# HGRN2 gate computation of the second layer in product form, with new issue-order edges around the GELU, branch-A merge and output projection

A Trainium2 kernel in Tile, reviewed for correctness before it was run.

## The reference

~~~python
import jax
import jax.numpy as jnp
from jax import lax
import numpy as np
D_MODEL = 1024
BATCH = 1
SEQ = 512
DEPTH = 2
A_HEADS = 4
A_KDIM = 128
A_VDIM = 128
A_CHUNK = 64
B_GROUPS = 4
B_GDIM = 128
B_CHUNK = 128
C_QHEADS = 8
C_KVHEADS = 2
C_HDIM = 64
C_WINDOW = 128
C_BLOCK = 128
ROPE_THETA = 500000.0
ROPE_DIM = C_HDIM // 4
N_BRANCH = 3
D_FF = 4 * D_MODEL
EPS = 1e-6
A_KW = A_HEADS * A_KDIM
A_VW = A_HEADS * A_VDIM
B_W = B_GROUPS * B_GDIM
C_QW = C_QHEADS * C_HDIM
C_KVW = C_KVHEADS * C_HDIM
BRANCH_W = A_VW
SPLIT_SIZES = (A_KW, A_VW, A_KW, A_KW, A_VW, B_W, B_W, C_QW, C_KVW, C_KVW, N_BRANCH * D_MODEL)
D_IN = sum(SPLIT_SIZES)
kernel_name = 'hybrid_hgrn2_gmlp_swa_encoder'
def rms_norm(x, w):
    xf = x.astype(jnp.float32)
    y = xf * lax.rsqrt(jnp.mean(xf * xf, axis=-1, keepdims=True) + EPS)
    return (y * w.astype(jnp.float32)).astype(x.dtype)
def layer_norm(x):
    xf = x.astype(jnp.float32)
    xc = xf - jnp.mean(xf, axis=-1, keepdims=True)
    return (xc * lax.rsqrt(jnp.mean(xc * xc, axis=-1, keepdims=True) + EPS)).astype(x.dtype)
def partial_rope(t, pos):
    half = ROPE_DIM // 2
    inv = ROPE_THETA ** (-jnp.arange(half, dtype=jnp.float32) * (2.0 / ROPE_DIM))
    ang = pos[:, None] * inv[None, :]
    cos = jnp.cos(ang)[None, :, None, :]
    sin = jnp.sin(ang)[None, :, None, :]
    tf = t[..., :ROPE_DIM].astype(jnp.float32)
    t1, t2 = tf[..., :half], tf[..., half:]
    rot = jnp.concatenate([t1 * cos - t2 * sin, t2 * cos + t1 * sin], axis=-1)
    return jnp.concatenate([rot.astype(t.dtype), t[..., ROPE_DIM:]], axis=-1)
def window_attention(q, k, v, sink):
    bsz, s_len = q.shape[0], q.shape[1]
    nb = s_len // C_BLOCK
    grp = C_QHEADS // C_KVHEADS
    qb = q.reshape(bsz, nb, C_BLOCK, C_KVHEADS, grp, C_HDIM)
    pad = ((0, 0), (C_BLOCK, C_BLOCK), (0, 0), (0, 0))
    def band(t):
        tp = jnp.pad(t, pad).reshape(bsz, nb + 2, C_BLOCK, C_KVHEADS, C_HDIM)
        return jnp.concatenate([tp[:, :-2], tp[:, 1:-1], tp[:, 2:]], axis=2)
    kb, vb = band(k), band(v)
    scores = jnp.einsum('bnqhgd,bnkhd->bnhgqk', qb, kb).astype(jnp.float32) * (C_HDIM ** -0.5)
    blk = jnp.arange(nb)[:, None, None]
    qpos = blk * C_BLOCK + jnp.arange(C_BLOCK)[None, :, None]
    kpos = (blk - 1) * C_BLOCK + jnp.arange(3 * C_BLOCK)[None, None, :]
    mask = (jnp.abs(qpos - kpos) <= C_WINDOW) & (kpos >= 0) & (kpos < s_len)
    scores = jnp.where(mask[None, :, None, None], scores, -jnp.inf)
    sink_l = sink.astype(jnp.float32).reshape(C_KVHEADS, grp)[None, None, :, :, None, None]
    m = jnp.maximum(jnp.max(scores, axis=-1, keepdims=True), sink_l)
    p = jnp.exp(scores - m)
    p = p / (jnp.sum(p, axis=-1, keepdims=True) + jnp.exp(sink_l - m))
    o = jnp.einsum('bnhgqk,bnkhd->bnqhgd', p.astype(v.dtype), vb)
    return o.reshape(bsz, s_len, C_QW)
def hgrn2_gate(z, lb):
    zf = z.astype(jnp.float32)
    log_f = jnp.logaddexp(jnp.log(lb), jnp.log1p(-lb) + jax.nn.log_sigmoid(zf))
    key = (1.0 - lb) * jax.nn.sigmoid(-zf)
    return log_f, key
def gated_linear_scan(q, k, v, log_f):
    n, s_len = q.shape[0], q.shape[1]
    nc = s_len // A_CHUNK
    def to_chunks(t):
        return t.reshape(n, nc, A_CHUNK, A_HEADS, t.shape[-1]).transpose(1, 0, 3, 2, 4)
    qc, kc, vc = to_chunks(q), to_chunks(k), to_chunks(v)
    bc = jnp.cumsum(to_chunks(log_f), axis=3)
    tri = jnp.tril(jnp.ones((A_CHUNK, A_CHUNK), dtype=bool))
    def step(state, inp):
        qt, kt, vt, bt = inp
        b_last = bt[:, :, -1:, :]
        o_inter = jnp.einsum('nhck,nhkv->nhcv', qt * jnp.exp(bt), state)
        diff = bt[:, :, :, None, :] - bt[:, :, None, :, :]
        decay = jnp.exp(jnp.where(tri[:, :, None], diff, -jnp.inf))
        attn = jnp.einsum('nhtk,nhsk,nhtsk->nhts', qt, kt, decay)
        o_intra = jnp.einsum('nhts,nhsv->nhtv', attn, vt)
        state = jnp.exp(b_last[:, :, 0, :])[..., None] * state + jnp.einsum(
            'nhsk,nhsv->nhkv', kt * jnp.exp(b_last - bt), vt)
        return state, o_inter + o_intra
    state0 = jnp.zeros((n, A_HEADS, A_KDIM, A_VDIM), jnp.float32)
    _, o = lax.scan(step, state0, (qc, kc, vc, bc))
    return o.transpose(1, 0, 3, 2, 4).reshape(n, s_len, A_HEADS, A_VDIM)
def hgrn2_bidirectional(q, i, zf_fwd, zf_bwd, lb):
    bsz, s_len = q.shape[0], q.shape[1]
    shp = (bsz, s_len, A_HEADS, A_KDIM)
    qf = q.astype(jnp.float32).reshape(shp)
    vf = i.astype(jnp.float32).reshape(bsz, s_len, A_HEADS, A_VDIM)
    lf_f, k_f = hgrn2_gate(zf_fwd.reshape(shp), lb[0])
    lf_b, k_b = hgrn2_gate(zf_bwd.reshape(shp), lb[1])
    def flip(t):
        return t[:, ::-1]
    o = gated_linear_scan(
        jnp.concatenate([qf, flip(qf)], axis=0),
        jnp.concatenate([k_f, flip(k_b)], axis=0),
        jnp.concatenate([vf, flip(vf)], axis=0),
        jnp.concatenate([lf_f, flip(lf_b)], axis=0))
    return o[:bsz] + flip(o[bsz:])
def spatial_gating(u, v, w_s, b_s):
    bsz, s_len = u.shape[0], u.shape[1]
    nb = s_len // B_CHUNK
    vn = layer_norm(v).reshape(bsz, nb, B_CHUNK, B_GROUPS, B_GDIM)
    mixed = jnp.einsum('bnpgc,gqp->bnqgc', vn, w_s) + b_s.T[None, None, :, :, None]
    return u * mixed.reshape(bsz, s_len, B_W)
def setup_inputs(seed: int = 0) -> dict:
    key = jax.random.key(seed)
    ks = jax.random.split(key, 14)
    f32 = jnp.float32
    def nrm(k, shape, scale):
        return jax.random.normal(k, shape, f32) * scale
    return {
        'x': nrm(ks[0], (BATCH, SEQ, D_MODEL), 1.0),
        'w_in': nrm(ks[1], (DEPTH, D_MODEL, D_IN), D_MODEL ** -0.5),
        'ln1': 1.0 + nrm(ks[2], (DEPTH, D_MODEL), 0.02),
        'lb_logits': nrm(ks[3], (DEPTH, 2, A_KW), 0.5),
        'a_norm': 1.0 + nrm(ks[4], (DEPTH, A_VDIM), 0.02),
        'w_s': nrm(ks[5], (DEPTH, B_GROUPS, B_CHUNK, B_CHUNK), B_CHUNK ** -0.5),
        'b_s': 1.0 + nrm(ks[6], (DEPTH, B_GROUPS, B_CHUNK), 0.1),
        'sink': nrm(ks[7], (DEPTH, C_QHEADS), 0.5),
        'w_br': nrm(ks[8], (DEPTH, N_BRANCH, BRANCH_W, D_MODEL), BRANCH_W ** -0.5),
        'w_out': nrm(ks[9], (DEPTH, D_MODEL, D_MODEL), D_MODEL ** -0.5),
        'ln2': 1.0 + nrm(ks[10], (DEPTH, D_MODEL), 0.02),
        'w_up': nrm(ks[11], (DEPTH, D_MODEL, D_FF), D_MODEL ** -0.5),
        'w_down': nrm(ks[12], (DEPTH, D_FF, D_MODEL), D_FF ** -0.5),
        'final_norm': 1.0 + nrm(ks[13], (D_MODEL,), 0.02),
    }
def reference(x, w_in, ln1, lb_logits, a_norm, w_s, b_s, sink, w_br, w_out, ln2, w_up, w_down, final_norm):
    bsz, s_len = x.shape[0], x.shape[1]
    pos = jnp.arange(s_len, dtype=jnp.float32)
    p = jax.nn.softmax(lb_logits.astype(jnp.float32), axis=0)
    cum = jnp.cumsum(p, axis=0)
    lower = (cum - cum[0:1]).reshape(DEPTH, 2, A_HEADS, A_KDIM)
    offsets = np.cumsum(SPLIT_SIZES)[:-1].tolist()
    for l in range(DEPTH):
        xn = rms_norm(x, ln1[l])
        z = xn @ w_in[l]
        a_q, a_i, a_ff, a_fb, a_g, b_u, b_v, c_q, c_k, c_v, gz = jnp.split(z, offsets, axis=-1)
        o_a = hgrn2_bidirectional(a_q, a_i, a_ff, a_fb, lower[l])
        y_a = (rms_norm(o_a, a_norm[l]) * jax.nn.silu(a_g.astype(jnp.float32).reshape(o_a.shape)))
        y_a = y_a.astype(x.dtype).reshape(bsz, s_len, A_VW)
        y_b = spatial_gating(jax.nn.gelu(b_u), jax.nn.gelu(b_v), w_s[l], b_s[l])
        qh = partial_rope(c_q.reshape(bsz, s_len, C_QHEADS, C_HDIM), pos)
        kh = partial_rope(c_k.reshape(bsz, s_len, C_KVHEADS, C_HDIM), pos)
        vh = c_v.reshape(bsz, s_len, C_KVHEADS, C_HDIM)
        y_c = window_attention(qh, kh, vh, sink[l])
        gates = jax.nn.sigmoid(gz.reshape(bsz, s_len, N_BRANCH, D_MODEL))
        merged = (gates[:, :, 0] * (y_a @ w_br[l, 0])
                  + gates[:, :, 1] * (y_b @ w_br[l, 1])
                  + gates[:, :, 2] * (y_c @ w_br[l, 2]))
        x = x + merged @ w_out[l]
        hn = rms_norm(x, ln2[l])
        x = x + jnp.square(jax.nn.relu(hn @ w_up[l])) @ w_down[l]
    return rms_norm(x, final_norm)
_drawn_inputs = setup_inputs
def setup_inputs(seed=0):
    import zlib
    import numpy as np
    out = dict(_drawn_inputs(seed))
    spreads = {}
    factors = {}
    for name, (base, spread) in spreads.items():
        noise = np.random.default_rng([zlib.crc32(name.encode()), seed]).standard_normal(out[name].shape)
        drawn = base * np.exp(spread * noise) if base else spread * noise
        out[name] = jnp.asarray(drawn.astype(out[name].dtype))
    for name, factor in factors.items():
        out[name] = (out[name] * factor).astype(out[name].dtype)
    return out
~~~

## The kernel before

This version passed the check below.

Parts that the change does not touch are left out, as marked.

~~~python
import contextlib
import math
import numpy as np
import concourse.bass as bass
from concourse import mybir
F32 = mybir.dt.float32
F32R = mybir.dt.float32r
U8 = mybir.dt.uint8
AF = mybir.ActivationFunctionType
ALU = mybir.AluOpType
P = 128
S = 512
D = 1024
KT = D // P
DEPTH = 2
NH = 4
EPS = 1e-6
CW = 1024
GA = 0.044715
GC = 0.7978845608028654
NEG = -3.0e38
LEVELS = [1, 2, 4, 8, 16, 32, 64]
A_Q, A_I, A_FF, A_FB, A_G, B_U, B_V = [i * 512 for i in range(7)]
C_Q, C_K, C_V, G_Z = 3584, 4096, 4224, 4352
def ap_of(t, off, dims):
    return bass.AP(tensor=t.tensor, offset=t.offset + off, ap=[t.ap[0]] + dims)
def _chunk_keys():
# ... lines 28 to 44 left out
CHUNK = {k: i for i, k in enumerate(_chunk_keys())}
def trunk(tc, x0v, xT, xt, ws, fnb, bsb, snk, wst, rope, cmask, amask, ident, out):
# ... lines 47 to 49 left out
    def pool(**kw):
        p = tc.tile_pool(**kw)
# ... lines 52 to 58 left out
    SLOTS = {"x": 16, "l": 8, "l2": 4, "tv": 8, "rb": 1, "jk": 1,
# ... lines 60 to 64 left out
    HOME = {t: p for p, ts in {"G": ("xs", "zt"), "Y1": ("yh",), "br": ("q", "a", "ao", "g", "ch"), "Y2": ("yi", "th", "mg"), "mlp": ("h",)}.items() for t in ts}
    part = {}
    BANKS = {"m": 2, "a": 2, "c": 2, "s": 2}
    GROUPS = (("m", "m", "c", "c"), ("a", "a", "s", "s"))
    WR, WB, NZ, NCT, NSM, NQ = 2, 3, 3, 4, 3, 10
# ... lines 70 to 72 left out
    def T(tag, name, dt=F32):
        where = part[HOME[tag]] if tag in HOME else sb
        return where.tile([P, S], dt, tag=tag, bufs=SLOTS[tag], name=nm(name))
# ... lines 76 to 81 left out
    def Z4(name):
        z4[:] = [sb.tile([P, 4, S], F32, tag="z4", bufs=1, name=nm(name)), 0]
# ... lines 84 to 87 left out
    def Z2(name):
        return part["br"].tile([P, 2, S], F32, tag="z2", bufs=NZ, name=nm(name))
    def SM(tag, w):
        return pad.tile([P, w], F32, tag="sm_" + tag, bufs=4 if tag == "lb" else NSM, name=nm(tag))
    def CT(name):
        return part["br"].tile([P, 3 * P], F32, tag="ct", bufs=NCT, name=nm(name))
    def KD(name):
        return part["br"].tile([P, 3 * P], F32, tag="kd", bufs=3, name=nm(name))
    def PT(tag, name):
        return ps.tile([P, S], F32, tag="p_" + tag, bufs=BANKS[tag], name=nm(name))
# ... lines 98 to 108 left out
    def const(src, shape, dt=F32, name=None, q=nc.sync):
        t = cst.tile(shape, dt, name=name)
# ... lines 111 to 118 left out
    for _ in range(10):
        nc.tensor.matmul(wp.rearrange("p (a b) -> p a b", a=4), warm, ap_of(warm, 0, [[0, 4], [1, P]]), start=True, stop=True)
    ones_t = cst.tile([P, 1], F32, name="ones_t")
    nc.vector.memset(ones_t, 1.0)
    onep_t = cst.tile([P, 1], F32, name="onep_t")
    nc.vector.memset(onep_t, 1.0)
    mhalf_t = cst.tile([P, 4], F32, name="mhalf_t")
    nc.vector.memset(mhalf_t, -0.5)
    pad_t = pad.tile([P, 120], F32, name="pad_t")
# ... lines 128 to 137 left out
    def wload(*key):
        if key in ready:
            return ready.pop(key)
        with hp():
            raw = sb.tile([P, CW], F32, tag="wr", bufs=WR, name=nm("wr"))
            with tc.issue_after(last_u[0].ins) if key[:3] == (0, "f", 1) else contextlib.nullcontext():
                last_w[0] = nc.sync.dma_start(raw, ws[CHUNK[key]])
            return wsplit(raw)
    def uload(*key):
        raw = []
        for i in range(10):
            t = part["wq"].tile([P, CW], F32, tag="wq", bufs=NQ, name=nm("wq"))
            if i < 8:
                with hp():
                    d = nc.sync.dma_start(t, ws[CHUNK[key + (i // 2, i % 2)]])
                    if key == (0, "un", 0):
                        last_u[0] = d
            raw.append(t)
        return [raw[2 * q:2 * q + 2] for q in range(5)]
    def whl():
        return (sb.tile([P, CW], F32R, tag="wh", bufs=WB, name=nm("wh")),
                sb.tile([P, CW], F32R, tag="wl", bufs=WB, name=nm("wl")))
    def wsplit(raw):
        hi, lo = whl()
        nc.scalar.copy(hi, raw)
        nc.vector.tensor_tensor(lo, raw, hi.bitcast(F32), ALU.subtract)
        return hi, lo
    def mm3(pt, whi, wlo, xhi, xlo, first, last):
        nc.tensor.matmul(pt, whi, xhi, start=first, stop=False)
        nc.tensor.matmul(pt, whi, xlo, start=False, stop=False)
        return nc.tensor.matmul(pt, wlo, xhi, start=False, stop=last)
    def proj_part(xs, pt, w, ks):
        hi, lo = w
        for k in ks:
            c = slice(k * P, (k + 1) * P)
            i = mm3(pt, hi[:, c], lo[:, c], xs[k][0], xs[k][1], k == 0, k == KT - 1)
        return i
    def proj(xs, name, *key, bank="m"):
        return proj_w(xs, name, wload(*key), bank=bank)
    def proj_w(xs, name, w, koff=0, bank="m"):
        hi, lo = w
        pt = PT(bank, name)
        for k, x in enumerate(xs):
            c = slice((koff + k) * P, (koff + k + 1) * P)
            mm3(pt, hi[:, c], lo[:, c], x[0], x[1], k == 0, k == len(xs) - 1)
        return pt
    def proj_four(xs, name, *key):
        pts = [PT(tag, name) for tag in ("m", "m", "a", "a")]
        for i in range(4):
            hi, lo = wload(*key, i)
            for k2 in range(2):
                k = 2 * i + k2
                for f in range(4):
                    c = slice(k2 * S + f * P, k2 * S + (f + 1) * P)
                    mm3(pts[f], hi[:, c], lo[:, c], xs[k][0], xs[k][1], k == 0, k == KT - 1)
        return pts
    def proj_tok(xs, name, key, group, mid=None):
        pts = [PT(tag, name) for tag in GROUPS[group]]
        nk = len(xs)
        for i in range(nk // 2):
            if mid and i == nk // 4:
                mid()
            hi, lo = wload(*key, i)
            for k2 in range(2):
                k = 2 * i + k2
                c = slice(k2 * S, (k2 + 1) * S)
                for t in range(4):
                    tt = slice(t * P, (t + 1) * P)
                    xh, xl = xs[k][0][:, tt], xs[k][1][:, tt]
                    nc.tensor.matmul(pts[t], xh, hi[:, c], start=k == 0, stop=False)
                    nc.tensor.matmul(pts[t], xl, hi[:, c], start=False, stop=False)
                    nc.tensor.matmul(pts[t], xh, lo[:, c], start=False, stop=k == nk - 1)
        return pts
    def split(src, hi, lo, scale=None):
        if scale is None:
            nc.scalar.copy(hi, src)
            return nc.vector.tensor_tensor(lo, src, hi.bitcast(F32), ALU.subtract)
        else:
            nc.scalar.activation(hi, src, AF.Copy, scale=scale)
            return nc.vector.scalar_tensor_tensor(lo, src, scale, hi.bitcast(F32), ALU.mult, ALU.subtract)
    def rstd_c(pt, n):
        w = pt.shape[1]
        t = SM("ms", 4)[:, 0:w]
        nc.vector.tensor_scalar(t, pt, 1.0 / n, EPS, ALU.mult, ALU.add)
        r = SM("rs", 4)[:, 0:w]
        nc.gpsimd.tensor_tensor(r, t, mhalf_t[:, 0:w], ALU.pow)
        return r
    def bcast(c):
        pt = PT("s", "bc")
        for j in range(4):
            nc.tensor.matmul(pt[:, j * P:(j + 1) * P], ap_of(c, j, [[0, P]]), id_t, start=True, stop=True)
        return pt
    class Norm:
        pass
    def norm_feat(l, xf, xrows):
        n = Norm()
        n.xs, n.xf = [], xf
        n.xs.append(x0_first)
        for k in range(1, KT):
            hi, lo = T("x", "xh", F32R), T("x", "xl", F32R)
            split(xf[k], hi, lo, ln_ap("ln1", l, k))
            n.xs.append((hi, lo))
        ss = SM("ss8", 8)
        for j, x in enumerate(xrows):
            nc.scalar.activation(T("jk", "jk"), x, AF.Square, accum_out=ss[:, j:j + 1])
        for k in range(KT):
            nc.scalar.activation(xf[k], xf[k], AF.Copy, scale=ln_ap("ln1", l, k))
        s = SM("s4", 4)
        with tc.high_priority():
            nc.vector.tensor_tensor(s, ap_of(ss, 0, [[2, 4]]), ap_of(ss, 1, [[2, 4]]), ALU.add)
            n.rc = rstd_c(s, D)
        return n
    def norm_tok(which, l, xr, keep, unit=1.0):
        n = Norm()
        n.xs, n.xf = [None] * KT, [None] * KT
        n.ss = SM("ss8", 8)
        def add(t, fl):
            j = T("jk", "jk")
# ... lines 256 to 286 left out
    HT = 2 * P
    def two(pr, i):
        return tuple(x[:, i * HT:(i + 1) * HT] for x in pr)
    def left_first(new, u):
        p1 = new().rearrange("p (a b) -> p a b", a=2)
        split(u[:, 0:HT], p1[:, 0], p1[:, 1])
        sb_ = part["wq"].tile([P, 2, HT], F32, tag="sf", bufs=2, name=nm("sf"))
        i = nc.vector.tensor_tensor(sb_[:, 0], u[:, 0:HT], u[:, HT:], ALU.subtract)
        return {"i": i, 1: (p1[:, 0], p1[:, 1]), "u": u, "s": sb_}
    def left_second(new, h, v):
        V = nc.vector
# ... lines 298 to 303 left out
    def left_sums(new, h, u, v, sb_=None):
        V = nc.vector
        a11, a21, a12, a22 = u[:, 0:HT], u[:, HT:], v[:, 0:HT], v[:, HT:]
        if sb_ is None:
            sb_ = part["wq"].tile([P, 2, HT], F32, tag="sf", bufs=2, name=nm("sf"))
            V.tensor_tensor(sb_[:, 0], a11, a21, ALU.subtract)
        sa = part["wq"].tile([P, 2, HT], F32, tag="sf", bufs=2, name=nm("sf"))
# ... lines 311 to 313 left out
        split(sa.rearrange("p a b -> p (a b)"), *a_)
        V.scalar_tensor_tensor(sb_[:, 1], a12, -1.0, sa[:, 1], ALU.mult, ALU.subtract)
        b_ = (new(), new())
        split(sb_.rearrange("p a b -> p (a b)"), *b_)
        h.update({5: two(a_, 0), 6: two(a_, 1), 7: two(b_, 0), 3: two(b_, 1)})
    def left_x(n):
        res = []
        for k in range(4):
            h = {1: two(n.xs[k], 0), 2: two(n.xs[k + 4], 0), 4: two(n.xs[k + 4], 1)}
            left_sums(lambda: T("xs", "xs", F32R), h, n.xf[k], n.xf[k + 4])
            res.append(h)
        return res
    def early_sums(raw):
        b11, b12, b22, b21, t1 = raw
# ... lines 328 to 331 left out
    def seven(raw, hs, name, on, order=(1, 2, 6, 7, 5, 4, 3), between=None, apart=False):
        b11, t3, b22, b21, t1 = raw
        V = nc.vector
        banks = {}
        use = {1: ("c", b11, "P1"), 2: ("m", b21, "P2"), 6: ("c", b11, "P16"), 7: ("a", t3, "P7"),
               5: ("c", t1, "P165"), 4: ("a", b21, "P74"), 3: ("c", b22, "P1653")}
        def mms(pt, p, k, xh, xl, hi, lo, c, start):
            t = slice(p * P, (p + 1) * P)
            nc.tensor.matmul(pt, xh[:, t], hi[:, c], start=start and k == 0, stop=False, skip_group_check=True)
            nc.tensor.matmul(pt, xl[:, t], hi[:, c], start=False, stop=False, skip_group_check=True)
            return nc.tensor.matmul(pt, xh[:, t], lo[:, c], start=False, stop=k == 3, skip_group_check=True)
        for n in order:
            tag, w, which = use[n]
            start = n in (1, 2, 7)
            if start:
                banks[tag] = [PT(tag, name + {"c": "A", "m": "B", "a": "C"}[tag]) for _ in range(2)]
            pts = banks[tag]
            with hp():
                for i in range(2):
                    if n == 6:
                        V.tensor_tensor(b11[i], t1[i], b22[i], ALU.add)
                    elif n == 4:
                        V.tensor_tensor(b21[i], b21[i], b11[i], ALU.add)
            split_w = []
            for s_ in range(2):
                with hp():
                    split_w.append(wsplit(w[s_]))
                if not apart or n != order[-1]:
                    for k2 in range(2):
                        c = slice(k2 * S, (k2 + 1) * S)
                        for p in range(2):
                            mms(pts[p], p, 2 * s_ + k2, *hs[2 * s_ + k2][n], *split_w[s_], c, start)
            for p in range(2):
                if apart and n == order[-1]:
                    with tc.issue_after(mm.ins) if p else contextlib.nullcontext():
                        for k in range(4):
                            c = slice((k % 2) * S, (k % 2 + 1) * S)
                            mm = mms(pts[p], p, k, *hs[k][n], *split_w[k // 2], c, start)
                with hp():
                    on(which, p, pts[p])
            if n == order[0] and between:
                between()
    def down(qd, raw, hs, acc, xr, r2, nr2, done, last):
        V = nc.vector
        def on(which, p, pt):
# ... lines 377 to 379 left out
            if qd == 3:
                r = r2 if sign > 0 else nr2
                V.scalar_tensor_tensor(xr[t][fl], pt, r[:, t:t + 1], xr[t][fl], ALU.mult, ALU.add)
                if which in ("P2", "P165", "P74", "P1653"):
                    done(t, fl)
            elif qd == 0 and which in ("P1", "P16", "P7", "P1653"):
                nc.scalar.activation(d, pt, AF.Copy, scale=float(sign))
            else:
                V.tensor_tensor(d, d, pt, ALU.add if sign > 0 else ALU.subtract)
        if qd == 3:
            for fl in range(2):
                for t in range(4):
                    V.scalar_tensor_tensor(xr[t][fl], acc[t][fl], r2[:, t:t + 1], xr[t][fl], ALU.mult, ALU.add)
        seven(raw, hs, "d", on, apart=last and qd == 3)
    def lower_bounds():
        a, b = vec_t[:, 42:50], vec_t[:, 50:58]
        V = nc.vector
        m = SM("lbm", 8)
        V.tensor_tensor(m, a, b, ALU.max)
        ea, eb = SM("lb", 8), SM("lb", 8)
        V.tensor_tensor(ea, a, m, ALU.subtract)
        V.tensor_tensor(eb, b, m, ALU.subtract)
        nc.scalar.activation(ea, ea, AF.Exp)
        nc.scalar.activation(eb, eb, AF.Exp)
        s = SM("lb", 8)
        V.tensor_tensor(s, ea, eb, ALU.add)
        V.reciprocal(s, s)
        V.tensor_tensor(ea, ea, s, ALU.mult)
        V.tensor_tensor(eb, eb, s, ALU.mult)
        lb = SM("lb", 8)
        V.tensor_tensor(lb, ea, eb, ALU.add)
        V.tensor_tensor(lb, lb, ea, ALU.subtract)
        om = SM("lb", 8)
        V.tensor_scalar(om, lb, -1.0, 1.0, ALU.mult, ALU.add)
        res = []
        for i, src in enumerate((om, lb)):
            g, z = SM("lb", 8), SM("lb", 8)
            V.tensor_scalar(z, src, 0.0, -1.0e30, ALU.is_le, ALU.mult)
            V.tensor_scalar(g, src, 1e-38, None, ALU.max)
            nc.scalar.activation(g, g, AF.Ln)
            r = cst.tile([P, 8], F32, name=f"lbr{i}")
            V.tensor_tensor(r, g, z, ALU.add)
            res.append(r)
        dl = cst.tile([P, 8], F32, name="lbd")
        V.tensor_tensor(dl, res[0], res[1], ALU.subtract)
        return res[0], res[1], dl
    def a_gates(l, h, z2, lbs):
        ex = part["br"].tile([P, 4, S], F32, tag="ex", bufs=1, name=nm("ex")) if h % 2 else Z4("ex")
        if h == 0:
            e = [T("zt", "ga") for _ in range(2)]
            both = [(e[d], z2[d]) for d in range(2)]
        else:
            e = Z2("ga")
            both = [(e, z2)]
            e, z2 = [e[:, 0], e[:, 1]], [z2[:, 0], z2[:, 1]]
        lfo = [ex[:, 3], ex[:, 1]]
        for e_, z_ in both:
            nc.scalar.activation(e_, z_, AF.Abs)
        for e_, z_ in both:
            nc.scalar.activation(e_, e_, AF.Exp, scale=-1.0)
        for e_, z_ in both:
            nc.scalar.activation(e_, e_, AF.Ln, bias=onep_t[:, 0:1])
        if l == 0:
            for d in range(2):
                nc.vector.scalar_tensor_tensor(lfo[d], z2[d], 0.0, e[d], ALU.min, ALU.subtract)
                nc.vector.tensor_tensor(ex[:, 2 * d], lfo[d], z2[d], ALU.subtract)
        else:
            l1p, llb, dl = lbs
            u = e
            for e_, z_ in both:
                nc.vector.scalar_tensor_tensor(e_, z_, 0.0, e_, ALU.min, ALU.subtract)
            for d in range(2):
                c = slice(d * 4 + h, d * 4 + h + 1)
                nc.vector.scalar_tensor_tensor(ex[:, 2 * d], u[d], l1p[:, c], z2[d], ALU.add, ALU.subtract)
                i = nc.scalar.activation(z2[d], u[d], AF.Abs, bias=dl[:, c])
                nc.vector.tensor_scalar(u[d], u[d], l1p[:, c], llb[:, c], ALU.add, ALU.max)
            with tc.issue_after(i.ins):
                for e_, z_ in both:
                    i = nc.scalar.activation(z_, z_, AF.Exp, scale=-1.0)
            with tc.issue_after(i.ins):
                for e_, z_ in both:
                    nc.scalar.activation(z_, z_, AF.Ln, bias=onep_t[:, 0:1])
            for d in range(2):
                nc.vector.tensor_tensor(lfo[d], u[d], z2[d], ALU.add)
        return ex
    def a_head(l, h, ex, q, vt, oa):
        at = part["br"].tile([P, 4, P], F32, tag="at", bufs=2, name=nm("at"))
        def attn(kk, qq):
            pt = PT("a", "at")
            for st in range(4):
                c = slice(st * P, (st + 1) * P)
                nc.tensor.matmul(pt[:, c], kk(st), qq[:, c], start=True, stop=True)
            return pt
        def put(pt, mi):
            mk = ap_of(amask_t, mi * P, [[0, 4], [1, P]])
            nc.vector.copy_predicated(at, mk, pt.rearrange("p (a b) -> p a b", a=4))
        X, R, Y, PP = 0, S, 2 * S, 3 * S
        for li, L in enumerate(LEVELS):
            nb = 256 // L
            shp = "p (b h i) -> p b h i"
            e_k = ap_of(ex, 0, [[2 * L, nb], [2 * S + L, 2], [1, L]])
            e_q = ap_of(ex, S, [[2 * L, nb], [2 * S + L, 2], [1, L]])
            qt = T("a", "qt")
            nc.scalar.activation(qt.rearrange(shp, b=nb, h=2), e_q, AF.Exp)
            nc.vector.tensor_tensor(qt, qt, q, ALU.mult)
            kt_ = T("a", "kt")
            nc.scalar.activation(kt_.rearrange(shp, b=nb, h=2), e_k, AF.Exp)
            if L == 1:
                pt = attn(lambda st: kt_[:, st * P:(st + 1) * P], qt)
                nc.scalar.copy(at, pt.rearrange("p (a b) -> p a b", a=4))
                key = Z2("key")
                nc.scalar.activation(key, ap_of(ex, 0, [[2 * S, 2], [1, S]]), AF.Exp)
                dg = key[:, 0]
                nc.gpsimd.tensor_tensor(dg, dg, key[:, 1], ALU.add)
                pt = attn(lambda st: dg[:, st * P:(st + 1) * P], q)
                put(pt, 0)
            else:
                pt = attn(lambda st: kt_[:, st * P:(st + 1) * P], qt)
                if L < 32:
                    put(pt, li)
                else:
                    for r in range(0, P, L):
                        o = r ^ L
                        nc.scalar.copy(at[r:r + L, :, o:o + L], ap_of(pt[r:r + L], o, [[P, 4], [1, L]]))
            d = [[2 * L, nb], [1, L]]
            z = [[2 * L, nb], [0, L]]
            for o_, ostep, i_, istep in ((X, PP + L - X, PP + 2 * L - 1, -L), (Y + L, R - Y - L, R, L)):
                o_ap = ap_of(ex, o_, [[ostep, 2]] + d)
                nc.vector.tensor_tensor(o_ap, o_ap, ap_of(ex, i_, [[istep, 2]] + z), ALU.add)
            yield
        W3 = 3 * P
# ... lines 511 to 514 left out
        for dr, (ko, qo) in enumerate(((0, P), (P, 0))):
# ... lines 516 to 525 left out
            st_ = part["br"].tile([P, 3, P], F32, tag="st", bufs=2, name=nm("st"))
# ... lines 527 to 564 left out
    def steps(run, n):
        for _ in range(n):
            with hp():
                next(run)
    def overlap(run, tail, side, between):
        for i in range(len(LEVELS)):
            steps(run, 1)
# ... lines 572 to 589 left out
    raw, hi, lo = sb.tile([P, CW], F32, tag="wr", bufs=WR, name=nm("wr")), *whl()
# ... lines 591 to 604 left out
    ready[(0, "bu", 1)] = wload(0, "bu", 1)
    for k in range(2, KT):
        x_load(k)
    for key in ((0, "bu", 2), (0, "bu", 3), (0, "f", 0, 0), (0, "f", 0, 1), (0, "q", 0)):
        raw = part["wq"].tile([P, CW], F32, tag="wq", bufs=NQ, name=nm("wq"))
        nc.sync.dma_start(raw, ws[CHUNK[key]])
        ready[key] = wsplit(raw)
    for i in range(8):
        t = T("tv", "xt")
        nc.sync.dma_start(t, xt[:, i // 2, (i % 2) * S:(i % 2 + 1) * S])
        x0r.append(t)
    id_t = const(ident, [P, P], name="id_t")
    n1 = norm_feat(0, x0, x0r)
    lbs = None
    xsrc = xt
    xspill = dram.tile([P, 4, D], F32, name="xspill")
    thd = dram.tile([P, 8, D], F32, name="thd")
    mgd = dram.tile([P, KT, S], F32, name="mgd")
    mcd = dram.tile([P, 4, S], F32, name="mcd")
    for l in range(DEPTH):
# ... lines 625 to 630 left out
        def a_ffb(h):
            z2 = Z2("z2") if h else None
            parts = [z2[:, d] if h else T("zt", "z2") for d in range(2)]
            for d in range(2):
                pt = proj(xs, f'f{h}', l, 'f', h, d)
                with hp():
                    nc.vector.tensor_tensor(parts[d], pt, n1.rb, ALU.mult)
            return a_gates(l, h, z2 if h else parts, lbs)
        def gates_0():
            return a_ffb(0), evac(proj(xs, "q", l, "q", 0), "l", "q")
        def project_0():
            pts = [proj(xs, "f0", l, "f", 0, d, bank="c") for d in range(2)]
            norm_rows(n1)
            z2 = [evac(pt, "zt", "z2") for pt in pts]
            return z2, proj(xs, "q", l, "q", 0, bank="s")
        def evac_0(z2, pt):
            return z2, evac(pt, "l", "q")
        def gelu2(z):
            sq = T("jk", "gs")
            nc.scalar.activation(sq, z, AF.Square, scale=math.sqrt(GA))
            nc.vector.scalar_tensor_tensor(sq, sq, 1.0, z, ALU.add, ALU.mult)
            nc.scalar.activation(sq, sq, AF.Tanh, scale=GC)
            nc.vector.scalar_tensor_tensor(z, sq, 1.0, z, ALU.add, ALU.mult)
            return z
        def project_bu():
            pts = proj_four(xs, "bu", l, "bu")
            if l == 0:
                head_0.extend(project_0())
            else:
                norm_rows(n1)
            return [evac(pt, "l2", "bu") for pt in pts]
        bu, head_0 = [], []
        if l == 0:
            bu = project_bu()
# ... lines 665 to 671 left out
        rc = n1.rc
        sc = SM("gsc", 12)
        nc.vector.tensor_scalar(sc[:, 0:4], rc, 0.5, None, ALU.mult)
        nc.vector.tensor_scalar(sc[:, 4:8], rc, -0.5, None, ALU.mult)
        nc.vector.tensor_scalar(sc[:, 8:12], rc, -1.0, None, ALU.mult)
        vt = [None] * 4
        bv = [None] * 4
        def on_tok(which, p, pt):
            A, V = nc.scalar, nc.vector
            lo_, hi_ = slice(p, p + 1), slice(2 + p, 3 + p)
            if which == "P1":
                vt[p] = T("tv", "vt")
                A.activation(vt[p], pt, AF.Copy, scale=rc[:, lo_])
            elif which == "P2":
                V.scalar_tensor_tensor(vt[p], pt, rc[:, lo_], vt[p], ALU.mult, ALU.add)
            elif which == "P16":
                vt[2 + p] = T("tv", "vt")
                A.activation(vt[2 + p], pt, AF.Copy, scale=rc[:, hi_])
            elif which == "P7":
                bv[2 + p] = T("tv", "bv")
                A.activation(bv[2 + p], pt, AF.Copy, scale=sc[:, 10 + p:11 + p])
            elif which == "P165":
                V.scalar_tensor_tensor(bv[2 + p], pt, sc[:, 10 + p:11 + p], bv[2 + p], ALU.mult, ALU.add)
            elif which == "P74":
                V.scalar_tensor_tensor(vt[2 + p], pt, rc[:, hi_], vt[2 + p], ALU.mult, ALU.add)
            else:
                bv[p] = T("tv", "bv")
                A.activation(bv[p], pt, AF.Copy, scale=sc[:, 8 + p:9 + p])
        def on_gate(i):
# ... lines 701 to 703 left out
            def on(which, p, pt):
                A, V = nc.scalar, nc.vector
# ... lines 706 to 712 left out
                else:
                    z = w.pop(({"P2": "P1", "P165": "P7", "P74": "P16"}[which], p))
                    V.tensor_tensor(z, z, pt, ALU.add)
                    t, fl, c = {"P2": (p, 0, p), "P165": (2 + p, 1, 6 + p), "P74": (2 + p, 0, 2 + p)}[which]
                    A.activation(z, z, AF.Tanh, scale=sc[:, c:c + 1])
                    keep(z, t, fl)
            return on
# ... lines 720 to 724 left out
        for u in range(3):
# ... lines 726 to 728 left out
            else:
                seven(raw, hx, "g", on_gate(u - 1), between=(lambda: head_0.extend(gates_0())) if u == early else None)
            if nxt:
                early_sums(nxt)
            raw = nxt
            if l == 0 and u == 1:
                head_0 = a_gates(l, 0, head_0[0], lbs), head_0[1]
        end("G")
        end("wq")
        begin("Y1")
        begin("br")
        if l == 0:
            amask_t = cst.tile([P, 7 * P], U8, name="amask_t")
            for i in range(2):
                w = slice(i * 448, (i + 1) * 448)
                am = T("a", "am")
                nc.sync.dma_start(am[:, 0:448], amask[:, w])
                nc.vector.tensor_copy(amask_t[:, w], am[:, 0:448])
            snk_t = const(bass.AP(tensor=snk.tensor, offset=snk.offset, ap=[[0, P], [1, 16]]), [P, 16], name="snk_t")
        cmask_t = part["br"].tile([P, 3 * P], F32, tag="cmask", bufs=1, name=nm("cmask"))
        nc.gpsimd.dma_start(cmask_t, cmask)
        wst_t, bsb_t, cos_t, sin_t = (T("l", n) for n in ("wst", "bsb", "cos", "sin"))
        nc.gpsimd.dma_start(wst_t, wst[l])
        nc.gpsimd.dma_start(bsb_t, bass.AP(tensor=bsb.tensor, offset=bsb.offset + l * 512, ap=[[0, P], [1, 512]]))
        nc.gpsimd.dma_start(cos_t, rope[:, 0])
        nc.gpsimd.dma_start(sin_t, rope[:, 1])
        oa = []
        run = a_head(l, 0, *head_0, vt, oa)
        steps(run, len(LEVELS))
        for i in range(4):
            gelu2(bu[i])
        for t in range(4):
            v = gelu2(bv[t])
            st = SM("bn", 6)
            nc.vector.bn_stats(st, v)
            mv = SM("mv", 2)
            nc.vector.bn_aggr(mv, st)
            rs = SM("lr", 1)
            nc.vector.tensor_scalar(rs, mv[:, 1:2], 4 * EPS, None, ALU.add)
            nc.gpsimd.tensor_tensor(rs, rs, mhalf_t[:, 0:1], ALU.pow)
            nc.vector.tensor_scalar(v, v, mv[:, 0:1], rs[:, 0:1], ALU.subtract, ALU.mult)
        yb = []
        for g in range(4):
            pt = PT("s", "mx")
            for n in range(4):
                nc.tensor.matmul(pt[:, n * P:(n + 1) * P], bv[n][:, g * P:(g + 1) * P], wst_t[:, g * P:(g + 1) * P], start=True, stop=True)
            y = T("g", "yb")
            bb = ap_of(bsb_t, g * P, [[0, 4], [1, P]])
            nc.vector.tensor_tensor(y.rearrange("p (a b) -> p a b", a=4), pt.rearrange("p (a b) -> p a b", a=4), bb, ALU.add)
            nc.vector.scalar_tensor_tensor(bu[g], y, 0.5, bu[g], ALU.mult, ALU.mult)
            yb.append(bu[g])
        def y_split(ys, tag):
            res = []
            for y in ys:
                hi, lo = T(tag, "yh", F32R), T(tag, "yl", F32R)
                split(y, hi, lo)
                res.append((hi, lo))
            return res
        ys = y_split(yb, "yh")
        wbr = [None]
        def merge_b(d):
            z = evac(proj(xs, "gz", l, "gz", d), "l2", "gz")
            with hp():
                nc.scalar.activation(z, z, AF.Tanh, scale=0.5)
            if d % 2 == 0:
                wbr[0] = wload(l, "yb", d // 2)
# ... lines 795 to 800 left out
        def gate_a():
            z = evac(proj(xs, "ag", l, "ag", len(sg)), "l2", "ag")
            th = T("jk", "th")
            nc.scalar.activation(th, z, AF.Tanh, scale=0.5)
            nc.vector.scalar_tensor_tensor(z, th, 1.0, z, ALU.add, ALU.mult)
            sg.append(z)
        for t in (cos_t, sin_t):
            nc.vector.tensor_tensor(t, t, n1.rb, ALU.mult)
# ... lines 809 to 816 left out
        def project(h):
            return a_ffb(h), evac(proj(xs, "q", l, "q", h), "q", "q")
        def head(h, gq, between={}):
            nonlocal run
            nxt = a_head(l, h, *gq, vt, oa)
# ... lines 822 to 877 left out
        def c_out(j, n, lo_, nb, Ps):
            if n == 0:
                yc.append(T("l", "yc"))
            pT = part["br"].tile([P, 3, 2, P], F32, tag="pT", bufs=1, name=nm("pT"))
# ... lines 882 to 917 left out
        banded = c_run()
        head(1, head_1, {2: lambda: fill(0), 5: lambda: fill(1)})
        head(2, project(2))
        fill(2, 3)
# ... lines 922 to 926 left out
        with later(30000):
# ... lines 928 to 931 left out
            for fl in range(2):
                th = gates("ch", 0, fl)
                pts = proj_tok(ys, "yC", (l, "y", 2, fl), 0)
                for t in range(4):
                    if fl == 0:
                        kept.append(T("l", "mC"))
                    m = th[t] if fl else kept[t]
                    with hp():
                        nc.vector.scalar_tensor_tensor(m, th[t], 1.0, pts[t], ALU.add, ALU.mult)
                    if fl:
                        nc.gpsimd.dma_start(mcd[:, t], m)
        ys = []
        for h in range(4):
            nc.vector.scalar_tensor_tensor(oa[h], oa[h], 0.5, sg[h], ALU.mult, ALU.mult)
            hi, lo = T("tv", "yh", F32R), T("tv", "yl", F32R)
            split(oa[h], hi, lo)
            ys.append((hi, lo))
        end("br")
        begin("Y2")
        mcs = []
        def turn_sum(fl):
            for d in range(4 * fl, 4 * fl + 4):
                pt = PT("s" if fl else "c", "mT")
                for t in range(4):
                    nc.tensor.transpose(pt[:, t * P:(t + 1) * P], mcs[fl][t][:, (d % 4) * P:(d % 4 + 1) * P], id_t)
                hi, lo = T("yi", "mgh", F32R), T("yi", "mgl", F32R)
                m = T("th", "mB")
                nc.gpsimd.dma_start(m, mgd[:, d])
                with hp():
                    nc.vector.tensor_tensor(m, m, pt, ALU.add)
                    split(m, hi, lo)
                ms[d] = (hi, lo)
        ms = [None] * KT
        for fl in range(2):
            th = gates("th" if fl else "l2", 1, fl)
            mc = kept if fl == 0 else [T("mg", "mC") for _ in range(4)]
            if fl:
                for t in range(4):
                    nc.gpsimd.dma_start(mc[t], mcd[:, t])
            pts = proj_tok(ys, "yA", (l, "y", 0, fl), fl)
            for t in range(4):
                with hp():
                    nc.vector.scalar_tensor_tensor(th[t], th[t], 1.0, pts[t], ALU.add, ALU.mult)
                    nc.vector.tensor_tensor(mc[t], mc[t], th[t], ALU.add)
            mcs.append(mc)
            if fl == 0:
                turn_sum(0)
        xr = [[T("l", "xr"), T("l", "xr")] for _ in range(4)]
        def residual():
            for fl in range(2):
                for t in range(4):
                    with tc.issue_after(last_w[0].ins):
                        nc.sync.dma_start(xr[t][fl], xsrc[:, t, fl * S:(fl + 1) * S])
        n2 = norm_tok("ln2", l, xr, False)
        for fl in range(2):
            pts = proj_tok(ms, "wo", (l, "wo", fl), fl, None if fl else lambda: (residual(), turn_sum(1)))
            for t in range(4):
                with hp():
                    nc.vector.scalar_tensor_tensor(xr[t][fl], pts[t], 0.5, xr[t][fl], ALU.mult, ALU.add)
                    n2.add(t, fl)
            if fl == 0:
                with hp():
                    n2.turn(0, range(4), "cccc")
        first = [(PT("m", "up0"), wload(l, "up", 0, 0))]
        i = proj_part(n2.xs, *first[0], range(4))
        with hp(), tc.issue_after(i.ins):
            tp = n2.turn(1, range(4), "ssaa")
        with hp():
            n2.end()
        with tc.issue_after(tp.ins):
            for f in (1, 2):
                first.append((PT("c" if f == 2 else "m", "up0"), wload(l, "up", 0, f)))
                proj_part(n2.xs, *first[f], range(4))
        r2 = SM("r2", 4)
        nc.vector.tensor_tensor(r2, n2.rc, n2.rc, ALU.mult)
        nr2 = SM("r2", 4)
        nc.vector.tensor_scalar(nr2, r2, -1.0, None, ALU.mult)
        end("Y2")
# ... lines 1010 to 1017 left out
        def finish(ts):
            n = len(ts)
            ss = SM("s4", 4)[:, 0:n]
            nc.vector.scalar_tensor_tensor(ss, ap_of(n1.ss, 2 * ts[0], [[2, n]]), EPS, ap_of(n1.ss, 2 * ts[0] + 1, [[2, n]]), ALU.add, ALU.add)
            rc = SM("rs", 4)[:, 0:n]
            nc.gpsimd.tensor_tensor(rc, ss, mhalf_t[:, 0:n], ALU.pow)
            for i, t in enumerate(ts):
                nc.scalar.activation(xr[t][0], xr[t][0], AF.Copy, scale=rc[:, i:i + 1])
                nc.vector.scalar_tensor_tensor(xr[t][1], xr[t][1], rc[:, i:i + 1], fn_t[1], ALU.mult, ALU.mult)
                for fl in range(2):
# ... lines 1028 to 1173 left out
_NAMES = ["x0v", "xT", "xt", "ws", "fnb", "bsb", "snk", "wst", "rope", "cmask", "amask", "ident"]
def kernel(**inputs):
# ... lines 1176 to 1181 left out
    for name in _NAMES:
        v = np.ascontiguousarray(host[name])
        arrays[f"in_{name}_dram"] = v
        args.append(nc.dram_tensor(f"in_{name}_dram", v.shape, mybir.dt.from_np(v.dtype), kind="ExternalInput").ap())
    args.append(nc.dram_tensor("out_0_dram", (P, 4, D), F32, kind="ExternalOutput").ap())
# ... lines 1187 to 1192 left out
~~~

## The change

In the second layer, the gate logarithms are rebuilt from e = exp(-relu(z)) and w = exp(-relu(-z)), so that log f = ln(lb·e + w) - ln(e + w) and log key = l1p - relu(z) - ln(e + w). All four logarithms then come from one Ln activation over `ex`, and `lower_bounds` returns only `l1p` and a clamped lower bound. Further scheduling edges hold the last GELU Tanh behind a weight cast of the gate product, place the first two transposes of the second merge half ahead of the k = 3 output-projection matmuls, and delay two merge multiplies behind the first half's last sum. The aim is fewer activation-table switches and a tensor queue that does not stall on the second half.

~~~diff
--- before.py
+++ after.py
@@ -156,11 +156,12 @@
         return [raw[2 * q:2 * q + 2] for q in range(5)]
     def whl():
         return (sb.tile([P, CW], F32R, tag="wh", bufs=WB, name=nm("wh")),
                 sb.tile([P, CW], F32R, tag="wl", bufs=WB, name=nm("wl")))
+    cast_i, third = [None], [None]
     def wsplit(raw):
         hi, lo = whl()
-        nc.scalar.copy(hi, raw)
+        cast_i[0] = nc.scalar.copy(hi, raw)
         nc.vector.tensor_tensor(lo, raw, hi.bitcast(F32), ALU.subtract)
         return hi, lo
     def mm3(pt, whi, wlo, xhi, xlo, first, last):
         nc.tensor.matmul(pt, whi, xhi, start=first, stop=False)
@@ -194,18 +195,18 @@
     def proj_tok(xs, name, key, group, mid=None):
         pts = [PT(tag, name) for tag in GROUPS[group]]
         nk = len(xs)
         for i in range(nk // 2):
-            if mid and i == nk // 4:
-                mid()
             hi, lo = wload(*key, i)
             for k2 in range(2):
                 k = 2 * i + k2
                 c = slice(k2 * S, (k2 + 1) * S)
+                turned = mid() if mid and k == nk // 2 - 1 else None
                 for t in range(4):
                     tt = slice(t * P, (t + 1) * P)
                     xh, xl = xs[k][0][:, tt], xs[k][1][:, tt]
-                    nc.tensor.matmul(pts[t], xh, hi[:, c], start=k == 0, stop=False)
+                    with tc.issue_after(turned.ins) if turned else contextlib.nullcontext():
+                        nc.tensor.matmul(pts[t], xh, hi[:, c], start=k == 0, stop=False)
                     nc.tensor.matmul(pts[t], xl, hi[:, c], start=False, stop=False)
                     nc.tensor.matmul(pts[t], xh, lo[:, c], start=False, stop=k == nk - 1)
         return pts
     def split(src, hi, lo, scale=None):
@@ -355,8 +356,10 @@
             split_w = []
             for s_ in range(2):
                 with hp():
                     split_w.append(wsplit(w[s_]))
+                if between and n == order[2] and s_ == 0:
+                    third[0] = cast_i[0]
                 if not apart or n != order[-1]:
                     for k2 in range(2):
                         c = slice(k2 * S, (k2 + 1) * S)
                         for p in range(2):
@@ -410,20 +413,17 @@
         V.tensor_tensor(lb, ea, eb, ALU.add)
         V.tensor_tensor(lb, lb, ea, ALU.subtract)
         om = SM("lb", 8)
         V.tensor_scalar(om, lb, -1.0, 1.0, ALU.mult, ALU.add)
-        res = []
-        for i, src in enumerate((om, lb)):
-            g, z = SM("lb", 8), SM("lb", 8)
-            V.tensor_scalar(z, src, 0.0, -1.0e30, ALU.is_le, ALU.mult)
-            V.tensor_scalar(g, src, 1e-38, None, ALU.max)
-            nc.scalar.activation(g, g, AF.Ln)
-            r = cst.tile([P, 8], F32, name=f"lbr{i}")
-            V.tensor_tensor(r, g, z, ALU.add)
-            res.append(r)
-        dl = cst.tile([P, 8], F32, name="lbd")
-        V.tensor_tensor(dl, res[0], res[1], ALU.subtract)
-        return res[0], res[1], dl
+        g, z = SM("lb", 8), SM("lb", 8)
+        V.tensor_scalar(z, om, 0.0, -1.0e30, ALU.is_le, ALU.mult)
+        V.tensor_scalar(g, om, 1e-38, None, ALU.max)
+        nc.scalar.activation(g, g, AF.Ln)
+        l1p = cst.tile([P, 8], F32, name="l1p")
+        V.tensor_tensor(l1p, g, z, ALU.add)
+        lbc = cst.tile([P, 8], F32, name="lbc")
+        V.tensor_scalar(lbc, lb, 1e-38, None, ALU.max)
+        return l1p, lbc
     def a_gates(l, h, z2, lbs):
         ex = part["br"].tile([P, 4, S], F32, tag="ex", bufs=1, name=nm("ex")) if h % 2 else Z4("ex")
         if h == 0:
             e = [T("zt", "ga") for _ in range(2)]
@@ -432,36 +432,40 @@
             e = Z2("ga")
             both = [(e, z2)]
             e, z2 = [e[:, 0], e[:, 1]], [z2[:, 0], z2[:, 1]]
         lfo = [ex[:, 3], ex[:, 1]]
-        for e_, z_ in both:
-            nc.scalar.activation(e_, z_, AF.Abs)
-        for e_, z_ in both:
-            nc.scalar.activation(e_, e_, AF.Exp, scale=-1.0)
-        for e_, z_ in both:
-            nc.scalar.activation(e_, e_, AF.Ln, bias=onep_t[:, 0:1])
         if l == 0:
+            for e_, z_ in both:
+                nc.scalar.activation(e_, z_, AF.Abs)
+            for e_, z_ in both:
+                nc.scalar.activation(e_, e_, AF.Exp, scale=-1.0)
+            for e_, z_ in both:
+                nc.scalar.activation(e_, e_, AF.Ln, bias=onep_t[:, 0:1])
             for d in range(2):
                 nc.vector.scalar_tensor_tensor(lfo[d], z2[d], 0.0, e[d], ALU.min, ALU.subtract)
                 nc.vector.tensor_tensor(ex[:, 2 * d], lfo[d], z2[d], ALU.subtract)
         else:
-            l1p, llb, dl = lbs
-            u = e
+            l1p, lbc = lbs
+            lf2 = ap_of(ex, 3 * S, [[-2 * S, 2], [1, S]])
+            kl2 = ap_of(ex, 0, [[2 * S, 2], [1, S]])
             for e_, z_ in both:
-                nc.vector.scalar_tensor_tensor(e_, z_, 0.0, e_, ALU.min, ALU.subtract)
+                nc.scalar.activation(e_, z_, AF.Relu)
+            for e_, z_ in both:
+                nc.scalar.activation(e_, e_, AF.Exp, scale=-1.0)
+            for lf_, z_ in zip(lfo, z2) if h == 0 else ((lf2, both[0][1]),):
+                nc.scalar.activation(lf_, z_, AF.Relu, scale=-1.0)
+            nc.scalar.activation(lf2, lf2, AF.Exp, scale=-1.0)
             for d in range(2):
                 c = slice(d * 4 + h, d * 4 + h + 1)
-                nc.vector.scalar_tensor_tensor(ex[:, 2 * d], u[d], l1p[:, c], z2[d], ALU.add, ALU.subtract)
-                i = nc.scalar.activation(z2[d], u[d], AF.Abs, bias=dl[:, c])
-                nc.vector.tensor_scalar(u[d], u[d], l1p[:, c], llb[:, c], ALU.add, ALU.max)
-            with tc.issue_after(i.ins):
-                for e_, z_ in both:
-                    i = nc.scalar.activation(z_, z_, AF.Exp, scale=-1.0)
-            with tc.issue_after(i.ins):
-                for e_, z_ in both:
-                    nc.scalar.activation(z_, z_, AF.Ln, bias=onep_t[:, 0:1])
+                nc.vector.tensor_tensor(ex[:, 2 * d], e[d], lfo[d], ALU.add)
+                nc.vector.scalar_tensor_tensor(lfo[d], e[d], lbc[:, c], lfo[d], ALU.mult, ALU.add)
             for d in range(2):
-                nc.vector.tensor_tensor(lfo[d], u[d], z2[d], ALU.add)
+                c = slice(d * 4 + h, d * 4 + h + 1)
+                nc.vector.tensor_scalar(e[d], z2[d], 0.0, l1p[:, c], ALU.max, ALU.subtract)
+            nc.scalar.activation(ex, ex, AF.Ln)
+            nc.vector.tensor_tensor(lf2, lf2, kl2, ALU.subtract)
+            for d in range(2):
+                nc.vector.scalar_tensor_tensor(ex[:, 2 * d], ex[:, 2 * d], -1.0, e[d], ALU.mult, ALU.subtract)
         return ex
     def a_head(l, h, ex, q, vt, oa):
         at = part["br"].tile([P, 4, P], F32, tag="at", bufs=2, name=nm("at"))
         def attn(kk, qq):
@@ -644,13 +648,14 @@
             z2 = [evac(pt, "zt", "z2") for pt in pts]
             return z2, proj(xs, "q", l, "q", 0, bank="s")
         def evac_0(z2, pt):
             return z2, evac(pt, "l", "q")
-        def gelu2(z):
+        def gelu2(z, after=None):
             sq = T("jk", "gs")
             nc.scalar.activation(sq, z, AF.Square, scale=math.sqrt(GA))
             nc.vector.scalar_tensor_tensor(sq, sq, 1.0, z, ALU.add, ALU.mult)
-            nc.scalar.activation(sq, sq, AF.Tanh, scale=GC)
+            with tc.issue_after(after.ins) if after else contextlib.nullcontext():
+                nc.scalar.activation(sq, sq, AF.Tanh, scale=GC)
             nc.vector.scalar_tensor_tensor(z, sq, 1.0, z, ALU.add, ALU.mult)
             return z
         def project_bu():
             pts = proj_four(xs, "bu", l, "bu")
@@ -757,9 +762,9 @@
         steps(run, len(LEVELS))
         for i in range(4):
             gelu2(bu[i])
         for t in range(4):
-            v = gelu2(bv[t])
+            v = gelu2(bv[t], third[0] if l and t == 3 else None)
             st = SM("bn", 6)
             nc.vector.bn_stats(st, v)
             mv = SM("mv", 2)
             nc.vector.bn_aggr(mv, st)
@@ -952,17 +957,20 @@
         def turn_sum(fl):
             for d in range(4 * fl, 4 * fl + 4):
                 pt = PT("s" if fl else "c", "mT")
                 for t in range(4):
-                    nc.tensor.transpose(pt[:, t * P:(t + 1) * P], mcs[fl][t][:, (d % 4) * P:(d % 4 + 1) * P], id_t)
+                    tp = nc.tensor.transpose(pt[:, t * P:(t + 1) * P], mcs[fl][t][:, (d % 4) * P:(d % 4 + 1) * P], id_t)
+                if d % 4 == 1:
+                    pair = tp
                 hi, lo = T("yi", "mgh", F32R), T("yi", "mgl", F32R)
                 m = T("th", "mB")
                 nc.gpsimd.dma_start(m, mgd[:, d])
                 with hp():
-                    nc.vector.tensor_tensor(m, m, pt, ALU.add)
+                    summed[0] = nc.vector.tensor_tensor(m, m, pt, ALU.add)
                     split(m, hi, lo)
                 ms[d] = (hi, lo)
-        ms = [None] * KT
+            return pair
+        ms, summed = [None] * KT, [None]
         for fl in range(2):
             th = gates("th" if fl else "l2", 1, fl)
             mc = kept if fl == 0 else [T("mg", "mC") for _ in range(4)]
             if fl:
@@ -970,9 +978,10 @@
                     nc.gpsimd.dma_start(mc[t], mcd[:, t])
             pts = proj_tok(ys, "yA", (l, "y", 0, fl), fl)
             for t in range(4):
                 with hp():
-                    nc.vector.scalar_tensor_tensor(th[t], th[t], 1.0, pts[t], ALU.add, ALU.mult)
+                    with tc.issue_after(summed[0].ins) if fl and t > 1 else contextlib.nullcontext():
+                        nc.vector.scalar_tensor_tensor(th[t], th[t], 1.0, pts[t], ALU.add, ALU.mult)
                     nc.vector.tensor_tensor(mc[t], mc[t], th[t], ALU.add)
             mcs.append(mc)
             if fl == 0:
                 turn_sum(0)
@@ -983,9 +992,9 @@
                     with tc.issue_after(last_w[0].ins):
                         nc.sync.dma_start(xr[t][fl], xsrc[:, t, fl * S:(fl + 1) * S])
         n2 = norm_tok("ln2", l, xr, False)
         for fl in range(2):
-            pts = proj_tok(ms, "wo", (l, "wo", fl), fl, None if fl else lambda: (residual(), turn_sum(1)))
+            pts = proj_tok(ms, "wo", (l, "wo", fl), fl, None if fl else lambda: (residual(), turn_sum(1))[1])
             for t in range(4):
                 with hp():
                     nc.vector.scalar_tensor_tensor(xr[t][fl], pts[t], 0.5, xr[t][fl], ALU.mult, ALU.add)
                     n2.add(t, fl)
~~~

## The check

The check is the build for the chip, then a run in the instruction-level simulator with its race detector on. The run must end, and the outputs must be finite and agree with the reference within bounds. The ways it can end:

A. it passes
B. a data race: two accesses to the same memory (SBUF, PSUM or DRAM) that nothing orders, a PSUM bank conflict among them
C. a semaphore race: a wait that different increments can meet, or an increment or clear that is not ordered with a wait and can change what the wait sees
D. deadlock or hang: instructions wait on each other for ever, whether the build finds the cycle, the simulator stops, or the run times out
E. NaN or inf turns up in an output or on the way
F. wrong values: finite, but they differ from the reference by more than the check allows
G. a read of memory that was never written or still holds another tile's data, or an access out of bounds
H. the build refuses the kernel: no space, an operand or instruction that the hardware rules do not allow, or a check of the builder such as low-precision accumulation
I. the chip stops the program with an error

## The review, before the run

**Gate algebra.** For z > 0, w = 1 and e = exp(-z). For z < 0, e = 1 and w = exp(z). In both cases sigmoid(z) = w/(e+w), so f = lb + (1-lb)·sigmoid(z) = (lb·e + w)/(e+w). The code writes e + w to `ex[:, 2 * d]`, then lb·e + w over `lfo[d]`. The sum reads `lfo[d]` before it is overwritten, and both are VectorE instructions on tracked tiles. The key becomes -ln(e+w) - (max(z,0) - l1p), which equals l1p + log_sigmoid(-z).

**Indices.** `lfo` is slices 3 and 1, and `lf2` starts at 3·S with step -2·S, giving slices 3 and 1. `kl2` gives 0 and 2. The subtraction therefore pairs 3 with 0 and 1 with 2, as `lfo[d]` pairs with `ex[:, 2*d]`. A negative outer step on a written operand already occurs in `a_head`: the second `o_ap` has step R-Y-L = -(S+L). In the h > 0 branch `both[0][1]` is still the whole [P,2,S] tile, because `both` is built before `z2` is rebound.

**Uninitialised reads and domain.** `nc.scalar.activation(ex, ex, AF.Ln)` reads all four slices, and all four have been written. e + w lies in [1,2]. lbc·e + w is positive, since max(e, w) = 1 and lbc ≥ 1e-38. Every exponential has a non-positive argument. Rounding in log f is about 1e-7 absolute, like the old form.

**Order of overwrites.** `e[d]` is replaced only after both its readers in the previous loop. `lf2 - kl2` reads the logarithm before the last `scalar_tensor_tensor` replaces it. Tile tracks these dependencies.

**Slots in `lower_bounds`.** Tag `lb` has 4 slots. `lb` now lives to the end beside `om`, `z` and `g`, which makes exactly four. `ea`, `eb` and `s` are all released by earlier instructions, so nothing waits in a circle. Constants shrink from three tiles to two.

**Slot for `ex`.** It is now first written by a Relu rather than a later VectorE operation. While it waits for its slot it holds only `z2` and `ga`, as before, so the slot graph gains no cycle.

**GELU edge.** `third[0]` is an ACT cast traced earlier in the code, and the Tanh is also on ACT. `jk` has one slot, but its later users also come later in the code. The third cast needs only earlier weight tiles and their matmuls. If no cast had been recorded, `after` would be None and the edge would vanish.

**Output projection.** nk = 8, so `mid` runs at k = 3, after `wload` for i = 1. `last_w` is the same DMA as before, and `ms[4..7]` is filled before k = 4 reads it. The edge points to the last transpose of d = 5. The transposes of d = 4 and 5 fill the two `s` banks, while the projection holds m, m, c, c. Had the edge named d = 6, it would also need the first sum to free a bank. These transposes need the branch-A results of the second half but nothing from the output projection. Only the first of three matmuls per t carries the edge. The others follow on the same PSUM tile, and start and stop stay at k = 0 and k = 7.

**Merge edge.** `summed[0]` is then the d = 3 sum of `turn_sum(0)`. It needs `c` banks and `th` tiles allocated before the second half's. The delayed multiplies for t = 2, 3 free `s` banks, which that sum never uses. For fl = 0 the conditional does not evaluate `summed[0].ins`.

**Builder.** `tensor_scalar` with immediate 0.0 and pointer `l1p[:, c]` mixes scalar kinds. The Trainium skill's page on DVE scalar operands says an immediate is fp32 whatever the other scalar's dtype, which implies the mix is allowed. `nc.scalar.copy(...)` must return an object with `.ins`, as the other calls do.

**Least trust:** the two edges around `turn_sum(1)`, because they join PE order, VectorE order and two-bank PSUM rotation. Every edge found points backwards in the code, and no slot release was found that closes a loop.

Chances: A 89%, B 1%, C 0.5%, D 4%, E 0.5%, F 2%, G 0.5%, H 2%, I 0.5%.

Forecast: A.

## The result

The version passed the check. It also gave the right result on a Trainium2 chip.

## Which parts matter

Each of these was run through the same check:

- the change without its part at lines 414 to 443 (from `res = []`) of the kernel before: was refused by the build ("ValueError: too many values to unpack (expected 2) /   line 738, in <lambda>: seven(raw, hx, "g", on_gate(u - 1), between=(lambda: head_0.extend(gates_0())) if u == early else None) /   line 647, in gates_0: return a_ffb(0), evac(proj(xs, "q", l, "q", 0), "l", "q")")

## Why

The result settles that the version as a whole builds, runs race-free and gives the right numbers. The reasons below are read from the code, and only one variant was run.

**Gate algebra.** With e = exp(-relu(z)) and w = exp(-relu(-z)), sigmoid(z) is w/(e+w), so f is (lb·e + w)/(e+w). The statement order keeps this true. `nc.vector.tensor_tensor(ex[:, 2 * d], e[d], lfo[d], ALU.add)` reads w before the next line puts lb·e + w over it. With those two lines swapped, the denominator would be e + lb·e + w: finite but wrong values (not run). `nc.vector.tensor_tensor(lf2, lf2, kl2, ALU.subtract)` likewise takes ln(e+w) before the last loop turns those slices into the log key. Tile orders each pair as written, since all of them access tracked tiles.

**Slices.** `ap_of(ex, 3 * S, [[-2 * S, 2], [1, S]])` names slices 3 and 1, and `kl2` names 0 and 2. The pairs match `lfo = [ex[:, 3], ex[:, 1]]`. A positive walk from slice 1 would subtract each direction's logarithm from the other's (not run).

**One Ln over all of `ex`.** All four slices are written before `nc.scalar.activation(ex, ex, AF.Ln)`. Since max(e, w) = 1 and `lbc` is at least 1e-38, every argument is positive. Without the clamp, a zero bound together with an underflowed w could give ln(0). These inputs are not shown to reach that case.

**Two ends of one interface.** The run without the change's part at lines 414 to 443, which also put back the shared Abs, Exp and Ln at the head of `a_gates`, kept the old three-value return beside the new `l1p, lbc = lbs`. The build stopped with "too many values to unpack (expected 2)". The first layer takes the `if l == 0` branch and never unpacks, so the mismatch shows only in the second. That run fixes the dependence between the two places and says nothing about values.

**Slots of tag `lb`.** There are four. The peak is `lb`, `om`, `z` and `g`; `ea`, `eb` and `s` have had their last readers by then.

**Output projection.** The call `turned = mid() if mid and k == nk // 2 - 1 else None` fires at k = 3. It fills `ms[4]` to `ms[7]` before k = 4 indexes them. Two trips later, `xs[4]` would still be None and the build would stop (not run). The holder side is earlier in the code: branch A's second half takes a, a, s, s, and its multiplies release the `s` banks. The transposes for d = 4 and d = 5 then fill those two banks. The waiting matmuls hold m, m, c, c, which the transposes do not use. The edge touches only k = 3, so `start=k == 0` still opens each accumulation group.

**Merge edge.** `summed[0]` holds the d = 3 sum of `turn_sum(0)`, coded before the second half's multiplies. It needs a `c` bank, not the `s` banks that the multiplies for t = 2 and 3 release. The waiter is later than the holder.

**GELU edge.** The cast kept in `third[0]` is coded before the Tanh, and both run on ScalarE. In code order the cast never needs the `jk` slot that the waiting GELU holds.

The evidence does not separate the three issue-order edges: none was removed alone. Whether they shorten the run is not shown. Several slot counts (`th`, `yi`) are in lines left out.

## On a chip

The pass leaves open the accuracy of the Exp and Ln tables for other inputs, which the new log f uses as a difference of two logarithms; the Trainium skill's page on ScalarE activation LUTs reports measured exp errors up to 165 ULP for inputs in [1,2), while the exponentials here take non-positive arguments. The reported Trainium2 run gave the right result, for the inputs of that run only.

## The review in hindsight

The forecast of A was right. Two steps decided it. The first derived (lb·e + w)/(e+w) and matched each slice of `lf2` with its `kl2` partner. The second placed every edge: "Every edge found points backwards in the code". It also counted the banks held on each side of `turn_sum(1)`, which a deadlock claim needs beside the tile slots, some of whose counts are not printed.

Two statements were weaker than they sounded. "Rounding in log f is about 1e-7 absolute" was given without a calculation and left out the activation-table error. The safer argument is that the old form also went through Exp and Ln, and that e+w is the same 1 + exp(-|z|). And "`lb` now lives to the end beside `om`, `z` and `g`" suggests a new peak. The old loop `for i, src in enumerate((om, lb)):` already kept `lb` alive through its first trip, so the peak of four was there before.

The review did not point out that `lower_bounds` and `a_gates` must change together, the one dependence that a run tested.

## What to carry to other kernels

When a helper's return value changes shape, check every place that unpacks it, including branches that only a later layer takes; here, in the variant that was run, the mismatch stopped the build in the second layer's gate call. When a formula is rebuilt in place, list the readers of each slice's old value and put the overwriting line after the last of them. For an added issue-order edge, place both ends in code order and count the banks and slots the waiter holds against those the awaited instruction needs.
